# A change to a kernel

A Trainium2 kernel in raw Bass. Each change is traced through the code before it is run; then its result is given, and at the end why.

## The inputs

From the reference program:

~~~python
D_MODEL = 1024
BATCH = 1
SEQ = 512
DEPTH = 1
MEM_LEN = 256
CONV_W = 512
CONV_WIDTH = 3
ATT_HEADS = 8
ATT_DH = 64
ATT_W = ATT_HEADS * ATT_DH
MOBA_BLOCK = 256
MOBA_TOPK = 3
Q_CHUNK = 16
MEM_HEADS = 4
MEM_DH = 128
MEM_W = MEM_HEADS * MEM_DH
NUM_BUCKETS = 32
MAX_EXACT = NUM_BUCKETS // 2
MAX_DISTANCE = 1024
D_FF = 2816
FFN_CONV_WIDTH = 3
N_BRANCHES = 3
RMS_EPS = 1e-6
NEG = -1e30
IN_SPLITS = [CONV_W, CONV_W, CONV_W, ATT_W, ATT_W, ATT_W, MEM_W, D_MODEL, D_MODEL, D_MODEL]
IN_COLS = sum(IN_SPLITS)
IN_OFFSETS = list(np.cumsum(IN_SPLITS)[:-1])
SSD_EXPAND = 2
SSD_D_INNER = SSD_EXPAND * D_MODEL
SSD_HEAD_DIM = 64
SSD_N_HEADS = SSD_D_INNER // SSD_HEAD_DIM
SSD_N_GROUPS = 4
SSD_D_STATE = 128
SSD_CONV = 4
SSD_CHUNK = 128
SSD_CONV_DIM = SSD_D_INNER + 2 * SSD_N_GROUPS * SSD_D_STATE
ATT_HEAD_DIM = 64
ATT_N_HEADS = D_MODEL // ATT_HEAD_DIM
ATT_N_KV = 4
ATT_WINDOW = 128
ATT_BLOCK = 128
ATT_SCALE = ATT_HEAD_DIM ** -0.5
ROPE_THETA = 500000.0
MOE_TOP_K = 2
def setup_inputs(seed=0):
    out = dict(first_inputs(seed))
    for name, value in second_inputs(seed + 1).items():
        if name != "x":
            out[name + "_2"] = value
    return out
def setup_inputs(seed=0):
    import zlib
    import numpy as np
    out = dict(_drawn_inputs(seed))
    spreads = {}
    factors = {'g_mem': 5.799,
     'b_gate': 8.0,
     'ffn_conv_b': 5.062,
     'norm1_g_2': 5.168,
     'conv_b_2': 4.745,
     'ssd_norm_g_2': 6.269,
     'q_norm_g_2': 8.0,
     'k_norm_g_2': 8.0,
     'sinks_2': 64.0,
     'norm2_g_2': 4.455,
     'b_router_group_2': 8.0,
     'b_router_expert_2': 8.0,
     'd_skip_2': 32.673}
    for name, (base, spread) in spreads.items():
        noise = np.random.default_rng([zlib.crc32(name.encode()), seed]).standard_normal(out[name].shape)
        drawn = base * np.exp(spread * noise) if base else spread * noise
        out[name] = __import__('jax').numpy.asarray(drawn.astype(out[name].dtype))
    for name, factor in factors.items():
        out[name] = (out[name] * factor).astype(out[name].dtype)
    return out
~~~

## The kernel

This version passes the check below. Parts that the changes do not touch are left out, as marked.

~~~python
import math
from contextlib import ExitStack
import numpy as np
import concourse.bass as bass
from concourse import mybir
F32 = mybir.dt.float32
F32R = mybir.dt.float32r
BF16 = mybir.dt.bfloat16
I32 = mybir.dt.int32
ACT = mybir.ActivationFunctionType
ALU = mybir.AluOpType
AX = mybir.AxisListType.X
# ... lines 13 to 31 left out
    at, out = 0, {}
# ... lines 33 to 39 left out
class Chunk:
    def __init__(self, name, half, kind):
        self.name, self.half, self.kind = name, half, kind
        self.place, self.slot, self.free = None, None, ()
class Part:
    def __init__(self, key, chunk, off, width):
        self.key, self.chunk, self.off, self.width = key, chunk, off, width
        self.place, self.free = None, ()
def names(kind, *slots):
    return [Chunk(n, h, kind) for n in slots for h in range(2)]
def weight_plan(WRo, Fo):
    first = names("t", "q", "k", "v", "qm", "mk", "mv", "cc", "cv", "cb")
    for g, y in (("ga", "yconv"), ("gb", "yattn"), ("gc", "ymem")):
        for h in range(2):
            first += [Chunk(f"{g}{h}", 0, "t"), Chunk(y, h, "t"), Chunk(f"{g}{h}", 1, "t")]
    first += names("t", "out0", "out1", *(f"up{i}" for i in range(11)), *(f"down{i}" for i in range(5)))
    first += [Chunk("down5", 0, "t")] + names("t", "bm", "cm")
    second = []
    for g in range(4):
# ... lines 59 to 69 stand in the diff
        if name[0] == "y":
            return "acc", ("y", name[1:], 2 * j + 1)
        if name in ("v", "mv", "q0", "q1", "kv"):
            return ("acc", (name, 1 if name == "mv" else 3)) if j == 3 else ("w_read", p.key)
        if name[:3] == "out":
            return ("acc", ("out", 3, int(name[3]))) if j == 3 else ("w_read", p.key)
        if name[:2] == "oo":
# ... lines 77 to 82 stand in the diff
    chunks, parts, out_of = first + second + third + fourth, [], {}
    for c in chunks:
        c.parts = []
        if c.kind != "r":
            n, w = (2, 1024) if c.kind == "t" else (1, 2048)
            c.parts = [Part((c.name, n * c.half + j), c, w * j, w) for j in range(n)]
            out_of[c.name, c.half] = c.parts
    for c in chunks:
        if c.name[0] == "y":
# ... lines 92 to 104 stand in the diff
    for i, c in enumerate(early):
        c.slot, c.place = i % 2, WRo + 2048 * (i % 2)
        c.free = emptied(early[i - 2]) if i > 1 else ()
    ring = [len(early) % 2, (len(early) + 1) % 2, 2]
    thirds = [p for c in third for p in c.parts]
    for i, c in enumerate(fourth):
        c.slot = ring[i % 3]
# ... lines 112 to 116 left out
    ps = [p for p in parts if id(p.chunk) in firsts]
    for i, p in enumerate(ps):
        p.place = WRo + 4096 + 2048 * (i % 4)
        p.free = (read_by(ps[i - 4]),) if i > 3 else ()
# ... lines 121 to 124 left out
        p.free = (read_by(xs[i - 2] if i > 1 else ps[i - 4]),)
    zs = [p for c in second for p in c.parts if p.key[0][0] == "z"]
    for i, p in enumerate(zs):
        p.place = WRo + (12288 if i % 2 else 4096)
        p.free = (read_by(zs[i - 2]),) if i > 1 else (("acc", ("y", "mem", 7)) if i else ("acc", ("cm", 3)),)
# ... lines 130 to 139 stand in the diff
        p.free = (read_by(oos[i - 2]) if i > 1 else ("acc", ("ao" if i else "so", 7)),)
    return chunks, parts, order, {(c.name, c.half): i for i, c in enumerate(chunks)}
class Events:
# ... lines 143 to 149 left out
    def tick(self, name, key=0, by=1):
        self.n[name] = self.n.get(name, 0) + by
        if self.made:
            assert self.value[name, key] == self.n[name], (name, key)
            return self.sem(name), by
        assert (name, key) not in self.value, (name, key)
        self.value[name, key] = self.n[name]
        return None, by
    def at(self, name, key=0):
        return (self.sem(name), self.value[name, key]) if self.made else (name, 0)
# ... lines 160 to 165 left out
    def wait_ge(self, sem, value):
        if self.seen.get(id(sem), 0) < value:
            self.seen[id(sem)] = value
            self.i.wait_ge(sem, value)
class Banks:
    def __init__(self, n):
        self.n, self.of = n, {}
        self.restart()
    def restart(self):
        self.i, self.back = 0, [None] * self.n
    def take(self, key, back, at=None):
        k = self.i % self.n if at is None else at
        self.i += at is None
        was, self.back[k] = self.back[k], back
        self.of[key] = k
        return k, was
class Feed:
    def __init__(self, one):
        self.one, self.n = one, 0
    def upto(self, e, n):
        while self.n < n:
            self.one(e, self.n)
            self.n += 1
# ... lines 189 to 194 left out
def two_layers(nc, dram, out):
    ctx = ExitStack()
    with ctx:
# ... lines 198 to 200 left out
        at, tick = ev.at, ev.tick
# ... lines 202 to 207 left out
        Xo, HTo, MGo, GBo = alloc(4096), alloc(4096), alloc(4096), alloc(1024)
        WRo = alloc(16384)
        Fo = alloc(0)
        chunks, parts, PART, CHUNK = weight_plan(WRo, Fo)
# ... lines 212 to 221 left out
        PS = ctx.enter_context(nc.psum_tensor("PS", [128, 8, 512], F32))
        banks = Banks(8)
        def area(off, n):
            return AR[:, off:off + n]
        def rounded(off, n):
            if n > 512:
                return RF[off, n][:, :]
            return RF[off // 1024 * 1024, 1536][:, off % 1024:off % 1024 + n]
        def cut(ap, a):
            return ap.rearrange("p (a b) -> p a b", a=a)
        def ps(key):
            return PS[:, banks.of.get(key, 0), :]
        CP, CC, RR, WS = area(CPo, NCOL), area(CCo, NCS), area(RRo, NROW), area(WSo, 576)
        X, MG, GB = cut(area(Xo, 4096), 4), cut(area(MGo, 4096), 8), area(GBo, 1024)
        XN = cut(area(MGo, 4096), 4)
        HH, HL = ([rounded(o + 512 * k, 512) for k in range(8)] for o in (HTo, Xo))
        HL2 = [rounded(o + 512 * k, 512) for o in (Xo, MGo) for k in range(4)]
        MG2 = [area(o + 512 * k, 512) for o in (Xo + 2048, MGo + 2048) for k in range(4)]
        stat_at, stats = [0], {}
        def col(key, n):
            if key not in stats:
                stats[key] = stat_at[0]
                stat_at[0] += n
                assert stat_at[0] <= 560
            return AR[:, STo + stats[key]:STo + stats[key] + n]
# ... lines 247 to 253 left out
        def halves(name, j):
            p = parts[PART[name, j]]
            return rounded(p.place, p.width), rounded(p.place + p.width, p.width)
        def raw(name, u):
            return area(chunks[CHUNK[name, u]].place, 2048)
        ident, half = cc("ident"), cc("half")
# ... lines 260 to 283 left out
        YB = cut(area(Fo + 13312, 4096), 8)
# ... lines 285 to 297 left out
        YT = cut(area(Fo + 12032, 8192), 16)
        SNG = cut(GB, 2)
# ... lines 300 to 304 left out
        h8 = lambda ap: ap.rearrange("p (h d) -> p h d", h=8)
        triu = cc("triu")
# ... lines 307 to 325 stand in the diff
        XB = cut(area(MGo, 2048), 2)
        XT = cut(area(MGo + 2048, 2048), 2)
        f = WRo + 32768
# ... lines 329 to 355 left out
        class Norm:
            def __init__(self, name, src, n, g, hi, lo, xn):
                self.name, self.src, self.n, self.g, self.hi, self.lo, self.xn = name, src, n, g, hi, lo, xn
            def ss(self, i):
                return col(("norm", self.name), self.n)[:, i:i + 1]
            def low(self, k):
                return "v_out", (self.name, "l", k) + ((1,) if self.lo is HL2 else ())
# ... lines 363 to 365 left out
        N3 = Norm("n3", X, 4, "norm1_g", HH, HL2, YB.rearrange("p (i a) c -> p i (a c)", a=2))
        CONV = {"bm": (16, BT), "cm": (20, CT)}
        GATES1 = (("conv", "ga", 0, "cl"), ("attn", "gb", 1, "ql"), ("mem", "gc", 2, "om"))
        def gate_free(n):
            if n < 2:
                return "bvec", 0
# ... lines 372 to 381 stand in the diff
                    b, was = banks.take((N.name, k), ("v_out", (N.name, "l", k)))
                    if was:
# ... lines 384 to 389 left out
            def product(o, ws, xs, start, stop):
                e.i.matmul(o, ws[0], xs[0], start=start, stop=False)
                e.i.matmul(o, ws[0], xs[1], start=False, stop=False)
                return e.i.matmul(o, ws[1], xs[0], start=False, stop=stop)
            def tile(name, j, N, back, n=512):
                b, was = banks.take((name, j), back)
                if was:
                    e.wait_ge(*at(*was))
                e.wait_ge(*at("w_lo", (name, j)))
                wh, wl = (cut(w, 8) for w in halves(name, j))
                for k in range(8):
                    e.wait_ge(*at(*N.low(k)))
                    m = product(PS[:, b, 0:n], (wh[:, k, :], wl[:, k, :]), (N.hi[k], N.lo[k]), k == 0, k == 7)
                m.then_inc(*tick("acc", (name, j)))
            def rows(name, N, n, back, between=None):
# ... lines 405 to 410 left out
                for u in range(4):
                    e.wait_ge(*at("w_lo", (name, u)))
                    wh, wl = (cut(w, 2) for w in halves(name, u))
                    for i in range(n):
                        c = slice(128 * i, 128 * i + 128)
                        for k in range(2):
                            kk = 2 * u + k
                            e.wait_ge(*at(*N.low(kk)))
# ... lines 419 to 421 left out
                            m.then_inc(*tick("acc", (name, i)))
                    if u < 3:
# ... lines 424 to 436 stand in the diff
                for i in range(4):
# ... lines 438 to 450 left out
            def first_tiles(name, N, back, bs):
                own = [bs[2, 0], bs[2, 1], bs[0, 0], bs[0, 1]]
                for hf in range(2):
# ... lines 454 to 456 left out
                    for j in range(4):
                        if hf == 0:
                            _, was = banks.take((name, j), back(j), own[j])
                            e.wait_ge(*at(*was))
                            e.wait_ge(*at("w_lo", (name, j)))
                        wh, wl = (cut(w, 8) for w in halves(name, j))
# ... lines 463 to 565 left out
            def branch_1(bi):
                y, gate, _, low = GATES1[bi]
                for k in range(8):
                    tile(f"{gate}{k // 4}", k % 4, N1, ("a_out", ("gate", 8 * bi + k)))
# ... lines 570 to 573 left out
                    wh, wl = (cut(w, 8) for w in halves("y" + y, k // 2))
# ... lines 575 to 580 left out
            def dense_1():
                for name in ("qm", "mk", "cc", "cv", "cb"):
                    for j in range(4):
# ... lines 584 to 590 left out
                        back = {"cv": ("v_out", ("cv", j)), "cb": ("v_out", ("ab", j))}
                        tile(name, j, N1, back.get(name, ("v_out" if j % 2 else "a_out", (name, j))))
# ... lines 593 to 595 left out
                tile(name, j, N3, ("v_out", ("cs", tix, 3)))
# ... lines 597 to 599 left out
                    tile(name, j, N1, ("v_out" if j % 2 else "a_out", (name, j)))
# ... lines 601 to 614 left out
            bs, free = pairs_of_banks("out")
            def out_row(i, h, u):
# ... lines 617 to 620 left out
                wh, wl = (cut(w, 2) for w in halves(f"out{h}", u))
# ... lines 622 to 645 left out
                    tile(f"up{s}", j, N2, ("v_out", ("uc", s, j, 2)))
            bs, free = pairs_of_banks("dn")
            def down_row(i, k):
                c = slice(128 * i, 128 * i + 128)
                wh, wl = halves(f"down{k // 4}", k % 4)
# ... lines 651 to 707 left out
            def gate_rows(g, c):
# ... lines 709 to 711 left out
                for k in range(8):
                    e.wait_ge(*at("w_lo", (f"z{g}", k // 4)))
                    wh, wl = (cut(w, 4) for w in halves(f"z{g}", k // 4))
# ... lines 715 to 717 left out
            for g in range(4):
# ... lines 719 to 739 left out
                for c in range(4):
# ... lines 741 to 743 left out
                    if c:
# ... lines 745 to 747 left out
                        e.i.matmul(PS[:, b, :], CT[:, g, tc], PV, start=True, stop=True).then_inc(*tick("acc", ("of", g, c)))
# ... lines 749 to 766 left out
                turn(3, 2)
                turn(3, 3)
# ... lines 769 to 793 stand in the diff
                    e.wait_ge(*at(*was))
                    for i in range(4):
                        e.wait_ge(*at("v_out", ("qr", i)))
                        m = e.i.transpose(PS[:, b, 128 * i:128 * i + 128], QKf[:, i, 128 * t:128 * t + 128], ident)
                    m.then_inc(*tick("acc", ("qt", t)))
                def scores(p):
                    for half_ in range(2):
# ... lines 801 to 805 left out
                        e.wait_ge(*at("a_out", ("qt", 6)))
                        e.wait_ge(*at("v_out", ("qt", 7)))
# ... lines 808 to 815 left out
                        m.then_inc(*tick("acc", ("s2", p, half_)))
                scores(0)
                yield
                for p in range(8):
# ... lines 820 to 838 left out
                    for n in range(4):
                        srcs = [(0, 0)] if n == 0 else [(n - 1, 128 + 256 * (n - 1)), (n, 256 + 256 * (n - 1))]
                        for u, (kb, o) in enumerate(srcs):
                            for q in range(2):
                                kv = 2 * (p // 4) + q
                                m = e.i.matmul(PS[64 * q:64 * q + 64, b, 128 * n:128 * n + 128],
                                               VV2[:, kb, 64 * kv:64 * kv + 64], LB[:, (2 * p + q) % 4, o:o + 128],
# ... lines 846 to 858 stand in the diff
                    b, was = banks.take(("oo", i, h), ("v_out", ("oo", "m", i, h)))
                    bs[i, h] = b
                    e.wait_ge(*at(*was))
            def last(i, h, u, k0=0, k1=8):
                c = slice(128 * i, 128 * i + 128)
                e.wait_ge(*at("w_lo", (f"oo{h}", u)))
                wh, wl = (cut(w, 8) for w in halves(f"oo{h}", u))
# ... lines 866 to 890 left out
            for u in range(2):
                for i in range(4):
                    m = last(i, 0, u)
                if u == 0:
                    m.then_inc(*tick("w_read", ("oo0", 0)))
# ... lines 896 to 1005 left out
        def vector(e):
            def one_lo(e, n):
                p = parts[n]
                e.wait_ge(*at("w_hi", p.key))
                src = area(p.chunk.place + p.off, p.width)
                e.i.tensor_tensor(rounded(p.place + p.width, p.width), src, rounded(p.place, p.width).bitcast(F32), ALU.subtract).then_inc(
                    *tick("w_lo", p.key))
            lows = Feed(one_lo)
# ... lines 1014 to 1030 left out
                    e.i.tensor_copy(dst[:, j, 0:n], ps((name, j))[:, 0:n]).then_inc(*tick("v_out", (name, j)))
# ... lines 1032 to 1059 left out
                        e.i.tensor_scalar(Pi, Pi, rs[:, i:i + 1], None, ALU.mult).then_inc(*tick("v_out", ("p1", h, i)))
# ... lines 1061 to 1068 left out
                        e.i.tensor_scalar(nq, nq, 128.0 ** -0.5, None, ALU.mult).then_inc(*tick("v_out", ("mm", h, q)))
# ... lines 1070 to 1106 left out
            def branch_1(bi):
                y, gate, _, _ = GATES1[bi]
# ... lines 1109 to 1167 left out
                    e.i.tensor_scalar(AT[:, j, :], CCB[:, j, :], c[2], None, ALU.mult).then_inc(*tick("v_out", ("a2", j)))
# ... lines 1169 to 1195 left out
            def norm_add(st, N, gains, first):
# ... lines 1197 to 1200 left out
                    e.i.scalar_tensor_tensor(out=cut(N.xn[:, i, :], 2), in0=PS[:, k:k + 2, :], scalar=col((st, "ss", i), 1),
                                             in1=cut(GB, 2), op0=ALU.mult, op1=ALU.mult).then_inc(*tick("v_out", (st, "m", i)))
# ... lines 1203 to 1205 left out
                    e.i.tensor_tensor(X[:, i, :], X[:, i, :], N.xn[:, i, :], ALU.add).then_inc(*tick("v_out", (st, "x", i)))
                def low(j):
                    lows.upto(e, PART[first, j] + 1)
# ... lines 1209 to 1279 left out
                        e.i.tensor_tensor(y, YB[:, (4 * s + j - 2) % 8, :], y, ALU.mult).then_inc(*tick("v_out", ("fm", k)))
                        e.wait_ge(*at("a_out", ("fh", k)))
                        e.i.tensor_tensor(FL[k], y, FH[k].bitcast(F32), ALU.subtract).then_inc(*tick("v_out", ("fl", k)))
# ... lines 1283 to 1288 left out
                e.i.tensor_tensor(WDL, WD, WDH.bitcast(F32), ALU.subtract).then_inc(*tick("v_out", "wdl"))
# ... lines 1290 to 1301 left out
            e.i.tensor_scalar(DT, DT, 0.0, None, ALU.max).then_inc(*tick("v_out", "dmx"))
            e.wait_ge(*at("v_out", "dmx"))
            e.i.tensor_tensor(DT, DT, DA, ALU.add).then_inc(*tick("v_out", "dt"))
            na = col("na", 32)
            e.wait_ge(*at("a_out", "na"))
            e.i.tensor_scalar(na, na, -1.0, None, ALU.mult).then_inc(*tick("v_out", "na"))
# ... lines 1308 to 1327 left out
                e.i.tensor_tensor(t1, t1, ZB[:, c % 2, :], ALU.mult).then_inc(*tick("v_out", ("fz", g, c)))
# ... lines 1329 to 1393 left out
                        e.i.tensor_tensor(h8(t1), h8(ps(("of", g, c))), b4(EXA, c, g), ALU.mult).then_inc(
                            *tick("v_out", ("of", g, c)))
# ... lines 1396 to 1401 left out
                            e.i.tensor_tensor(h8(PV), h8(PV), b4(CDE, c, g), ALU.mult).then_inc(*tick("v_out", ("pd", g, c)))
# ... lines 1403 to 1414 left out
                    e.i.tensor_tensor(t1, t1, T2, ALU.add).then_inc(*tick("v_out", ("t1", g, c)))
# ... lines 1416 to 1429 left out
            e.i.tensor_copy(pf, IA[:, 0:4]).then_inc(*tick("v_out", "pf"))
# ... lines 1431 to 1435 left out
            e.i.tensor_scalar(R2, R1, 1.0 / (2 * math.pi), 12582912.0, ALU.mult, ALU.add).then_inc(*tick("v_out", "r2"))
            e.wait_ge(*at("v_out", "r2"))
            e.i.tensor_scalar(R2, R2, 12582912.0, None, ALU.subtract).then_inc(*tick("v_out", "r3"))
# ... lines 1439 to 1446 left out
            e.i.tensor_scalar(R1, R1, math.pi - 1e-6, -math.pi + 1e-6, ALU.min, ALU.max).then_inc(*tick("v_out", "ang"))
            e.wait_ge(*at("a_out", "cos"))
            e.i.tensor_tensor(COS, COS, COS, ALU.mult).then_inc(*tick("v_out", "c2"))
            e.wait_ge(*at("v_out", "c2"))
            e.i.tensor_scalar(COS, COS, -2.0, 1.0, ALU.mult, ALU.add).then_inc(*tick("v_out", "cos"))
            for u in range(4):
                ahead("q1", u)
            for u in range(4):
                lows.upto(e, min(PART["kv", u] + 4, PART["gs0", 0]))
            for i in range(4):
# ... lines 1457 to 1480 stand in the diff
                                      ALU.mult).then_inc(*tick("v_out", ("q1s", i)))
# ... lines 1482 to 1494 left out
                    e.i.tensor_tensor(va, q2, si, ALU.mult).then_inc(*tick("v_out", ("ra", i)))
                    e.i.tensor_tensor(vb, q1, si, ALU.mult).then_inc(*tick("v_out", ("rb", i)))
                    e.i.tensor_tensor(vc, q2, ci, ALU.mult).then_inc(*tick("v_out", ("rc", i)))
                    e.wait_ge(*at("v_out", ("rb", i)))
                    e.i.tensor_tensor(q1, q1, ci, ALU.mult).then_inc(*tick("v_out", ("rd", i)))
# ... lines 1500 to 1507 stand in the diff
                        *tick("v_out", ("qt", t)))
                def maxima(pos):
                    L, nm = LB[:, pos % 4, :], col(("nm2", pos), 4)
                    for half_ in range(2):
                        lo_, hi_ = (0, 384) if half_ == 0 else (384, 896)
                        e.wait_ge(*at("acc", ("s2", pos // 2, half_)))
                        e.wait_ge(*at("mask2"))
                        if pos > 3:
                            e.wait_ge(*at("acc", ("o2", pos // 2 - 2)))
                        else:
                            e.wait_ge(*at("v_out", ("qr", 3)))
                        e.i.scalar_tensor_tensor(out=L[:, lo_:hi_], in0=ps(("s2", pos, half_))[:, 0:hi_ - lo_], scalar=0.125,
                                                 in1=MKo[:, lo_:hi_], op0=ALU.mult, op1=ALU.add).then_inc(
                            *tick("v_out", ("lg2", pos, half_)))
                    e.wait_ge(*at("v_out", ("lg2", pos, 1)))
                    e.i.tensor_reduce(nm[:, 0:1], L[:, 0:128], AX, ALU.max).then_inc(*tick("v_out", ("ma", pos)))
                    e.i.tensor_reduce(nm[:, 1:4], m3(L[:, 128:896]), AX, ALU.max).then_inc(*tick("v_out", ("mb", pos)))
# ... lines 1525 to 1530 left out
                    e.i.tensor_tensor(rs, rs, nm, ALU.add).then_inc(*tick("v_out", ("rt", pos)))
# ... lines 1532 to 1534 left out
                    e.i.tensor_scalar(L[:, 0:128], L[:, 0:128], rs[:, 0:1], None, ALU.mult).then_inc(*tick("v_out", ("pa", pos)))
# ... lines 1536 to 1540 left out
                for p in range(8):
# ... lines 1542 to 1544 left out
                    yield
                    if p < 7:
# ... lines 1547 to 1561 stand in the diff
                e.wait_ge(*at("acc", ("ao", k)))
                e.i.tensor_tensor(GT2[:, g, :], GT2[:, g, :], ps(("ao", k)), ALU.mult).then_inc(*tick("v_out", ("gm2", n)))
                e.wait_ge(*at("v_out", ("gm2", n)))
                e.i.tensor_tensor(MG2[k], MG2[k], GT2[:, g, :], ALU.add).then_inc(*tick("v_out", ("ga2", n)))
                e.wait_ge(*at("a_out", ("gh2", k)))
                e.i.tensor_tensor(G2[1][k], MG2[k], G2[0][k].bitcast(F32), ALU.subtract).then_inc(*tick("v_out", ("gl2", k)))
# ... lines 1568 to 1575 left out
            def first(name, i, vals, mx, rev, mask, oh, add=None):
                e.i.tensor_reduce(mx, vals, AX, ALU.max).then_inc(*tick("v_out", (name + "m", i)))
# ... lines 1578 to 1581 left out
                e.i.tensor_reduce(ix[:, i:i + 1], mask, AX, ALU.max).then_inc(*tick("v_out", (name + "i", i)))
# ... lines 1583 to 1611 left out
                e.i.tensor_tensor(V16[:, i, :], O1[:, i, :], O2[:, i, :], ALU.add).then_inc(*tick("v_out", ("v16", i)))
            def value(j, O, B):
                e.i.tensor_tensor(B, O, bc(VAL[:, 4 * j:4 * j + 4], 64), ALU.mult).then_inc(*tick("v_out", ("value", j)))
# ... lines 1615 to 1622 left out
            e.i.tensor_scalar(VAL, IA[:, 96:104], -4096.0, None, ALU.add).then_inc(*tick("v_out", "val"))
# ... lines 1624 to 1635 left out
                e.i.tensor_reduce(sl, MK1, AX, ALU.add).then_inc(*tick("v_out", ("rank", j)))
# ... lines 1637 to 1645 left out
            e.i.tensor_scalar(IA[:, 128:160], IA[:, 16:48], 1, None, ALU.logical_shift_right).then_inc(*tick("v_out", "tok"))
            gs = col("gs", 4)
# ... lines 1648 to 1774 left out
        def scalar(e):
# ... lines 1776 to 1783 left out
            highs = Feed(one_hi)
# ... lines 1785 to 1849 left out
            def branch_1(bi):
                y, gate, bias, _ = GATES1[bi]
# ... lines 1852 to 2030 left out
            def gates(g, c):
# ... lines 2032 to 2035 left out
            for g in range(4):
# ... lines 2037 to 2053 left out
                e.i.activation(BR, cut(ps(("br", g)), 4), ACT.Copy).then_inc(*tick("a_out", ("br", g)))
# ... lines 2055 to 2075 left out
            for s, name in enumerate(("q0", "q1")):
# ... lines 2077 to 2079 left out
                for i in range(4):
                    e.wait_ge(*at("acc", (name, i)))
                    e.i.activation(QKf[:, i, 512 * s:512 * s + 512], ps((name, i)), ACT.Copy).then_inc(
# ... lines 2083 to 2110 stand in the diff
                        *tick("a_out", ("qt", t)))
                def exps(pos):
                    L = LB[:, pos % 4, :]
                    nm, rs = col(("nm2", pos), 4), col(("rs2", pos), 4)
# ... lines 2115 to 2124 left out
                for p in range(8):
# ... lines 2126 to 2129 left out
                    for pos in (2 * p, 2 * p + 1):
                        for half_ in range(2):
                            lo_, n_ = (0, 3) if half_ == 0 else (384, 4)
                            e.wait_ge(*at("acc", ("tt2", pos)))
# ... lines 2134 to 2142 stand in the diff
                e.wait_ge(*at("acc", ("o2", 7)))
                e.i.activation(G2[0][k], MG2[k], ACT.Copy).then_inc(*tick("a_out", ("gh2", k)))
            for u in range(4):
                highs.upto(e, min(PART["oo0", 0] + u + 2, len(parts)))
            def squared_3(i):
                e.wait_ge(*at("v_out", ("oo", "m", i, 1)))
                e.wait_ge(*at("acc", ("gt1", 3)))
                e.i.activation(XR[i] if i < 3 else SQ3, X[:, i, :], ACT.Square, accum_out=col("ss3", 4)[:, i:i + 1]).then_inc(
                    *tick("a_out", ("s3", i)))
            def turned_row(i):
                for hf in range(2):
                    e.wait_ge(*at("acc", ("hr", i, hf)))
                    e.wait_ge(*at("v_out", ("gl2", 7)))
                    e.i.activation(HR[:, 4 * hf:4 * hf + 4, 128 * i:128 * i + 128], cut(ps(("hr", i, hf)), 4),
                                   ACT.Copy).then_inc(*tick("a_out", ("hr", i, hf)))
            def scaled_3(i):
                e.wait_ge(*at("p_out", ("r3", i)))
                e.wait_ge(*at("acc", ("oo", 3, 0)))
                e.i.activation(XR[i] if i < 3 else SQ3, X[:, i, :], ACT.Copy, scale=col("ss3", 4)[:, i:i + 1]).then_inc(
# ... lines 2162 to 2177 left out
            e.i.activation(col("v2", 4), col("v2", 4), ACT.Exp).then_inc(*tick("a_out", "v2e"))
            def turned_rows(blk):
# ... lines 2180 to 2183 left out
                e.i.activation(xt[:, 4:8, :], cut(ps(("xt", blk, 1)), 4), ACT.Copy).then_inc(*tick("a_out", ("xt", blk, 1)))
# ... lines 2185 to 2522 left out
        def _(e):
            sync(Engine(e))
        @block.gpsimd
        def _(e):
            pool(Engine(e))
        @block.scalar
        def _(e):
            scalar(Engine(e))
        @block.tensor
        def _(e):
# ... lines 2533 to 2658 left out
~~~

## The check

Each version is built for the chip and then run in the instruction-level simulator with its race detector on. The run must end, and the outputs must be finite and agree with the reference within bounds. A version can fail by a data race, a semaphore race, a deadlock, NaN or inf, wrong values, a read of memory that it has not written, or a refusal by the build. The simulator fills memory that was never written with NaN and refuses most reads of bytes that still belong to an earlier tile.

## Change 1, to the kernel above

~~~diff
--- before.py
+++ after.py
@@ -59,11 +59,11 @@
         for h in range(2):
             second += [Chunk(f"xs{g}", h, "t"), Chunk(f"z{g}", h, "z")]
     third = names("t", "q0", "q1", "kv")
-    fourth = []
+    fourth = [Chunk("gs0", 0, "t"), Chunk("so0", 0, "r"), Chunk("gs0", 1, "t"), Chunk("so0", 1, "r"), Chunk("so1", 0, "r"),
+              Chunk("gs1", 0, "t"), Chunk("so1", 1, "r"), Chunk("so2", 0, "r"), Chunk("gs1", 1, "t"), Chunk("so2", 1, "t")]
+    fourth += names("t", "so3")
     for s in range(4):
-        fourth += [Chunk(f"gs{s // 2}", s % 2, "t"), Chunk(f"so{s}", 0, "r"), Chunk(f"so{s}", 1, "r")]
-    for s in range(4):
-        fourth += [Chunk(f"gt{s // 2}", s % 2, "t"), Chunk(f"ao{s // 2}", s % 2, "r")]
+        fourth += [Chunk(f"gt{s // 2}", s % 2, "t"), Chunk(f"ao{s // 2}", s % 2, "t")]
     fourth += names("z", "oo0", "oo1")
     def read_by(p):
         name, j = p.key
@@ -77,6 +77,10 @@
             return ("acc", ("oo", 3, int(name[2]))) if j == 1 else ("w_read", p.key)
         if name[:4] == "down":
             return ("acc", ("dn", 3, 1)) if p.key == ("down5", 1) else ("w_read", p.key)
+        if name[:2] == "so":
+            return ("acc", ("so", 2 * int(name[2]) + j // 2)) if j % 2 else ("w_read", p.key)
+        if name[:2] == "ao":
+            return "acc", ("ao", 4 * int(name[2]) + j)
         if name[0] == "z":
             return "acc", ("zt", int(name[1]), 3)
         return "acc", p.key
@@ -92,13 +96,15 @@
             g = {"yconv": "ga", "yattn": "gb", "ymem": "gc"}[c.name] + str(c.half)
             (a, b), (y, z), (d, e) = out_of[g, 0], c.parts, out_of[g, 1]
             parts += [a, y, b, d, z, e]
-        elif c.name[:2] not in ("ga", "gb", "gc"):
+        elif c.name[:2] == "ao":
+            (a, b), (y, z) = out_of["gt" + c.name[2], c.half], c.parts
+            parts += [a, y, b, z]
+        elif c.name[:2] not in ("ga", "gb", "gc", "gt"):
             parts += c.parts
     order = {p.key: i for i, p in enumerate(parts)}
     def emptied(c):
         if c.kind == "r":
-            return (("acc", ("so", 2 * int(c.name[2]) + c.half)),) if c.name[0] == "s" else (
-                ("acc", ("ao", 4 * int(c.name[2]) + 2 * c.half + 1)),)
+            return (("acc", ("so", 2 * int(c.name[2]) + c.half)),)
         return ("w_hi", c.parts[-1].key), ("w_lo", c.parts[-1].key)
     early = first + second + third
     firsts = {id(c) for c in first}
@@ -130,10 +136,10 @@
     for i, p in enumerate(thirds):
         p.place = WRo + 4096 + 2048 * ((i + 2) % 4)
         p.free = (read_by(thirds[i - 4] if i > 3 else xs[i - 2] if i < 2 else zs[-1]),)
-    gates = [p for c in fourth for p in c.parts if p.key[0][0] == "g"]
-    for i, p in enumerate(gates):
+    lasts = [p for p in parts if p.key[0][:2] in ("gs", "so", "gt", "ao")]
+    for i, p in enumerate(lasts):
         p.place = WRo + 6144 + 2048 * ((i + 1) % 3)
-        p.free = (read_by(gates[i - 3] if i > 2 else thirds[(8, 9, 11)[i]]),)
+        p.free = (read_by(lasts[i - 3] if i > 2 else thirds[(8, 9, 11)[i]]),)
     oos = [p for c in fourth for p in c.parts if p.key[0][0] == "o"]
     for i, p in enumerate(oos):
         p.place = Fo - 4096 if i % 2 else Fo + 12032
@@ -307,19 +313,25 @@
         f = Fo - 4096
         QKf = cut(area(f, 5120), 4)
         QK = area(f, 5120).rearrange("p (i h d) -> p i h d", i=4, h=20)
-        OT = cut(area(f, 4096), 8)
         QT2 = cut(area(f + 5120, 4096), 8)
         KT2 = cut(area(f + 9216, 1024), 2)
         VV2 = cut(area(f + 10240, 1024), 4)
         LB = cut(area(f + 11264, 3584), 4)
         MKo = area(f + 14848, 896)
         COS, SIN, R1, R2 = (area(f + 15744 + 32 * i, 32) for i in range(4))
-        TA, TB, TC = (area(f + 13056 + 160 * i, 160) for i in range(3))
-        SQ = area(f + 11264, 1280)
-        GT2 = SNG
+        TA, TB, TC = (area(f + 13824 + 160 * i, 160) for i in range(3))
+        SQ = cut(area(f + 11264, 2560), 2)
+        OH, OL = ([rounded(o + 512 * k, 512) for k in range(8)] for o in (f + 5120, f))
+        YH_AT = [(Fo, ("acc", ("qt", 7))), (Fo + 512, ("acc", ("qt", 7))), (GBo, ("v_out", ("fn", 3, 3))),
+                 (GBo + 512, ("v_out", ("fn", 3, 3))), (f + 9216, ("acc", ("s2", 7, 1))), (f + 9728, ("acc", ("s2", 7, 1))),
+                 (f + 14848, ("v_out", ("lg2", 15, 1))), (f + 15360, ("v_out", ("lg2", 15, 1)))]
+        YH_AT += [(f + 10240 + 512 * d, ("acc", ("o2", 7))) for d in range(8)]
+        YH = [rounded(o, 512) for o, _ in YH_AT]
+        YL = [rounded(Fo + 12032 + 512 * d, 512) for d in range(16)]
+        GT2 = cut(area(Fo + 19200, 1024), 2)
         m3 = lambda ap: ap.rearrange("p (n k) -> p n k", k=256)
-        G2 = ([rounded(Fo + 1024 + 512 * k, 512) for k in range(8)],
-              [rounded(Fo + 5120 + 512 * k, 512) for k in range(8)])
+        G2 = ([rounded(Fo + 5120 + 512 * k, 512) for k in range(8)],
+              [rounded(o, 512) for o in [Fo, Fo + 512] + [Fo + 9216 + 512 * k for k in range(5)] + [WRo + 10240]])
         HR = MG
         GUs = [WRo + 4096 * k for k in range(5)] + [HTo]
         DNs = [WRo + 20480 + 2048 * k for k in range(6)]
@@ -372,10 +384,7 @@
             m = n - 2
             return "v_out", ("gm" if m < 8 else "ga", m)
         def gate2_free(n):
-            if n < 2:
-                return "v_out", ("fn", 3, 3)
-            m = n - 2
-            return "v_out", ("gm2" if m < 8 else "ga2", m)
+            return ("v_out", ("ga2", n - 2)) if n > 9 else ("acc", ("so", 7))
         def tensor(e):
             def turned(N, consts=False):
                 for k in range(8):
@@ -424,13 +433,6 @@
                         m.then_inc(*tick("w_read", (name, u)))
                     if u == 1 and between:
                         between()
-            def plain(key, w, kt, c, src, back):
-                b, was = banks.take(key, back)
-                if was:
-                    e.wait_ge(*at(*was))
-                for k in range(kt):
-                    m = e.i.matmul(PS[:, b, :], w[:, k, c:c + 128], src[:, k, :], start=k == 0, stop=k == kt - 1)
-                m.then_inc(*tick("acc", key))
             def pairs_of_banks(st):
                 banks.i += banks.i % 2
                 bs, was = {}, {}
@@ -769,25 +771,59 @@
             rows("q0", N3, 4, lambda i: ("a_out", ("q0", i)), last_turned)
             rows("q1", N3, 4, lambda i: ("a_out", ("q1", i)))
             rows("kv", N3, 4, lambda i: ("v_out", ("v2", i)))
-            def dense_2():
-                for k in range(8):
-                    tile(f"gs{k // 4}", k % 4, N3, ("a_out", ("gate2", k)))
-                    yield
+            def gate_tile(k, us):
+                name, j = f"gs{k // 4}", k % 4
+                if us[0] == 0:
+                    b, was = banks.take((name, j), ("a_out", ("gate2", k)))
+                    e.wait_ge(*at(*was))
+                    e.wait_ge(*at("w_lo", (name, j)))
+                b = banks.of[name, j]
+                wh, wl = (cut(w, 8) for w in halves(name, j))
+                for u in us:
+                    for q in range(4 * u, 4 * u + 4):
+                        e.wait_ge(*at(*N3.low(q)))
+                        m = product(PS[:, b, :], (wh[:, q, :], wl[:, q, :]), (N3.hi[q], N3.lo[q]), q == 0, q == 7)
+                if us[-1] == 1:
+                    m.then_inc(*tick("acc", (name, j)))
+            def raw_tile(k, u):
+                if u == 0:
                     b, was = banks.take(("so", k), ("v_out", ("gm2", k)))
                     e.wait_ge(*at(*was))
                     c = CHUNK[f"so{k // 2}", k % 2]
                     e.wait_ge(*at(f"w_in{chunks[c].slot}", c))
                     e.wait_ge(*at("a_out", ("yt", 3, 3)))
-                    w = cut(raw(f"so{k // 2}", k % 2), 16)
-                    for d in range(16):
-                        m = e.i.matmul(PS[:, b, :], w[:, d, :], YT[:, d, :], start=d == 0, stop=d == 15)
-                        if d == 7:
-                            yield
+                b = banks.of["so", k]
+                w = cut(raw(f"so{k // 2}", k % 2), 16)
+                for d in range(8 * u, 8 * u + 8):
+                    m = e.i.matmul(PS[:, b, :], w[:, d, :], YT[:, d, :], start=d == 0, stop=d == 15)
+                if u == 1:
                     m.then_inc(*tick("acc", ("so", k)))
-                    yield
+            def dense_2():
+                gate_tile(0, (0, 1))
+                yield
+                raw_tile(0, 0)
+                yield
+                raw_tile(0, 1)
+                yield
+                gate_tile(1, (0, 1))
+                yield
+                gate_tile(2, (0, 1))
+                yield
+                for k in range(1, 5):
+                    raw_tile(k, 0)
+                    yield
+                    raw_tile(k, 1)
+                    yield
+                    gate_tile(k + 2, (0,))
+                    yield
+                    gate_tile(k + 2, (1,))
+                    yield
+                gate_tile(7, (0,))
+                yield
+                gate_tile(7, (1,))
+                yield
             def attention_2():
                 for i in range(4):
-                    yield
                     yield
                 for t in (8, 0, 1, 2, 3, 9, 4, 5, 6, 7):
                     b, was = banks.take(("qt", t), ("v_out" if t % 2 else "a_out", ("qt", t)))
@@ -846,13 +882,30 @@
                                                start=u == 0, stop=u == len(srcs) - 1)
                     m.then_inc(*tick("acc", ("o2", p)))
             zipped(dense_2(), attention_2())
+            for k in range(5, 8):
+                b, was = banks.take(("so", k), ("v_out", ("gm2", k)))
+                e.wait_ge(*at(*was))
+                for u in range(2):
+                    slot, j = f"so{k // 2}", 2 * (k % 2) + u
+                    e.wait_ge(*at("w_lo", (slot, j)))
+                    wh, wl = (cut(w, 8) for w in halves(slot, j))
+                    for q in range(8):
+                        d = 8 * u + q
+                        e.wait_ge(*at("v_out", ("yl", d)))
+                        m = product(PS[:, b, :], (wh[:, q, :], wl[:, q, :]), (YH[d], YL[d]), d == 0, d == 15)
+                    if u == 0:
+                        m.then_inc(*tick("w_read", (slot, j)))
+                m.then_inc(*tick("acc", ("so", k)))
             for k in range(8):
                 tile(f"gt{k // 4}", k % 4, N3, ("a_out", ("gate2", 8 + k)))
-                c = CHUNK[f"ao{k // 4}", k % 4 // 2]
-                e.wait_ge(*at(f"w_in{chunks[c].slot}", c))
-                e.wait_ge(*at("v_out", ("o2", 7)))
-                w = cut(raw(f"ao{k // 4}", k % 4 // 2)[:, 1024 * (k % 2):1024 * (k % 2) + 1024], 8)
-                plain(("ao", k), w, 8, 0, OT, ("v_out", ("gm2", 8 + k)))
+                b, was = banks.take(("ao", k), ("v_out", ("gm2", 8 + k)))
+                e.wait_ge(*at(*was))
+                e.wait_ge(*at("w_lo", (f"ao{k // 4}", k % 4)))
+                wh, wl = (cut(w, 8) for w in halves(f"ao{k // 4}", k % 4))
+                for p in range(8):
+                    e.wait_ge(*at("v_out", ("o2", p)))
+                    m = product(PS[:, b, :], (wh[:, p, :], wl[:, p, :]), (OH[p], OL[p]), p == 0, p == 7)
+                m.then_inc(*tick("acc", ("ao", k)))
             bs = {}
             for i in range(4):
                 for h in range(2):
@@ -1457,24 +1510,49 @@
                 e.wait_ge(*at("acc", ("kv", i)))
                 e.i.tensor_copy(QKf[:, i, 1024:1280], ps(("kv", i))[:, 0:256]).then_inc(*tick("v_out", ("k2", i)))
                 e.i.tensor_copy(VV2[:, i, :], ps(("kv", i))[:, 256:512]).then_inc(*tick("v_out", ("v2", i)))
+            def ahead2(name, j, n=3):
+                lows.upto(e, min(PART[name, j] + n, PART["oo0", 0]))
+            def gated_rows(k):
+                e.wait_ge(*at("a_out", ("gate2", k)))
+                e.wait_ge(*at("acc", ("so", k)))
+                e.i.tensor_tensor(MG2[k], MG2[k], ps(("so", k)), ALU.mult).then_inc(*tick("v_out", ("gm2", k)))
+            def branch_low(d):
+                e.wait_ge(*at("a_out", ("yh", d)))
+                e.wait_ge(*at("acc", ("so", 4)))
+                e.i.tensor_tensor(YL[d], YT[:, d, :], YH[d].bitcast(F32), ALU.subtract).then_inc(*tick("v_out", ("yl", d)))
             def dense_2():
-                for k in range(8):
-                    ahead2(f"gs{k // 4}", k % 4)
-                    yield
-                    yield
-                    e.wait_ge(*at("a_out", ("gate2", k)))
-                    e.wait_ge(*at("acc", ("so", k)))
-                    e.i.tensor_tensor(MG2[k], GT2[:, k % 2, :], ps(("so", k)), ALU.mult).then_inc(
-                        *tick("v_out", ("gm2", k)))
-                    yield
-            def ahead2(name, j):
-                lows.upto(e, min(PART[name, j] + 3, PART["oo0", 0]))
+                ahead2("gs0", 0, 2)
+                yield
+                yield
+                yield
+                ahead2("gs0", 1, 2)
+                yield
+                ahead2("gs0", 2, 2)
+                gated_rows(0)
+                yield
+                for k in range(1, 5):
+                    n = k + 2
+                    yield
+                    gated_rows(k)
+                    yield
+                    ahead2(f"gs{n // 4}", n % 4, 2)
+                    yield
+                    if k == 4:
+                        for d in range(4):
+                            branch_low(d)
+                    yield
+                ahead2("gs1", 3, 2)
+                for d in range(4, 8):
+                    branch_low(d)
+                yield
+                yield
             def attention_2():
-                for i in range(4):
+                def summed(i):
+                    e.wait_ge(*at("a_out", ("qs", i)))
+                    e.i.tensor_reduce(col(("qs", i), 20), SQ[:, i % 2, :].rearrange("p (h d) -> p h d", h=20), AX,
+                                      ALU.add).then_inc(*tick("v_out", ("qs", i)))
+                def turned_by(i):
                     ss = col(("qs", i), 20)
-                    e.wait_ge(*at("a_out", ("qs", i)))
-                    e.i.tensor_reduce(ss, SQ.rearrange("p (h d) -> p h d", h=20), AX, ALU.add).then_inc(
-                        *tick("v_out", ("qs", i)))
                     e.wait_ge(*at("p_out", ("qr", i)))
                     e.wait_ge(*at("a_out", ("q1", i)))
                     e.i.tensor_tensor(QK[:, i, :, :], QK[:, i, :, :], ss.unsqueeze(2).to_broadcast([128, 20, 64]),
@@ -1500,8 +1578,18 @@
                     e.wait_ge(*at("v_out", ("rd", i)))
                     e.i.tensor_tensor(q1, q1, va, ALU.subtract).then_inc(*tick("v_out", ("re", i)))
                     e.i.tensor_tensor(q2, vb, vc, ALU.add).then_inc(*tick("v_out", ("qr", i)))
-                    yield
-                    yield
+                summed(0)
+                summed(1)
+                turned_by(0)
+                yield
+                summed(2)
+                turned_by(1)
+                yield
+                summed(3)
+                turned_by(2)
+                yield
+                turned_by(3)
+                yield
                 for t in (1, 3, 9, 5, 7):
                     e.wait_ge(*at("acc", ("qt", t)))
                     e.i.tensor_copy(QT2[:, t, :] if t < 8 else KT2[:, t - 8, :], ps(("qt", t))).then_inc(
@@ -1547,15 +1635,24 @@
                         shares(2 * p + 2)
                         shares(2 * p + 3)
                     yield
-                    e.wait_ge(*at("acc", ("o2", p)))
-                    e.i.tensor_copy(OT[:, p, :], ps(("o2", p))).then_inc(*tick("v_out", ("o2", p)))
+                    e.wait_ge(*at("a_out", ("oh", p)))
+                    e.i.tensor_tensor(OL[p], ps(("o2", p)), OH[p].bitcast(F32), ALU.subtract).then_inc(
+                        *tick("v_out", ("o2", p)))
             zipped(dense_2(), attention_2())
+            ahead2("so2", 2, 2)
+            for d in range(8, 16):
+                branch_low(d)
+            for k in range(5, 8):
+                for u in range(2):
+                    ahead2(f"so{k // 2}", 2 * (k % 2) + u)
+                gated_rows(k)
             e.wait_ge(*at("wsmall"))
             e.i.tensor_tensor(WR72, WR72, cp("norm2_g", 0, 8).unsqueeze(2).to_broadcast([128, 8, 72]), ALU.mult).then_inc(
                 *tick("v_out", "wrg"))
             for k in range(8):
                 n, g = 8 + k, k % 2
                 ahead2(f"gt{k // 4}", k % 4)
+                ahead2(f"ao{k // 4}", k % 4)
                 e.wait_ge(*at("a_out", ("gate2", n)))
                 if k == 7:
                     lows.upto(e, PART["oo0", 0] + 1)
@@ -2083,28 +2180,64 @@
                         *tick("a_out", (name, i)))
             for u in range(4):
                 highs.upto(e, min(PART["kv", u] + 4, PART["gs0", 0]))
-            def ahead2(name, j):
-                highs.upto(e, min(PART[name, j] + 3, PART["oo0", 0]))
-            def gate(name, k, n):
-                ahead2(name, k % 4)
+            def ahead2(name, j, n=3):
+                highs.upto(e, min(PART[name, j] + n, PART["oo0", 0]))
+            def gate(name, k, n, dst):
                 e.wait_ge(*at("acc", (name, k % 4)))
-                e.wait_ge(*at(*gate2_free(n)))
-                e.i.activation(GT2[:, n % 2, :], ps((name, k % 4)), ACT.Sigmoid).then_inc(*tick("a_out", ("gate2", n)))
+                if n > 7:
+                    e.wait_ge(*at(*gate2_free(n)))
+                e.i.activation(dst, ps((name, k % 4)), ACT.Sigmoid).then_inc(*tick("a_out", ("gate2", n)))
+            def gate_s(k):
+                gate(f"gs{k // 4}", k, k, MG2[k])
+            def branch_high(d):
+                e.wait_ge(*at(*YH_AT[d][1]))
+                e.wait_ge(*at("a_out", ("yt", 3, 3)))
+                e.i.activation(YH[d], YT[:, d, :], ACT.Copy).then_inc(*tick("a_out", ("yh", d)))
             def dense_2():
-                for k in range(8):
-                    gate(f"gs{k // 4}", k, k)
-                    yield
-                    yield
-                    yield
+                ahead2("gs0", 0, 2)
+                yield
+                gate_s(0)
+                yield
+                yield
+                ahead2("gs0", 1, 2)
+                yield
+                gate_s(1)
+                ahead2("gs0", 2, 2)
+                gate_s(2)
+                yield
+                for k in range(1, 5):
+                    n = k + 2
+                    yield
+                    yield
+                    ahead2(f"gs{n // 4}", n % 4, 2)
+                    if k == 4:
+                        for d in range(4):
+                            branch_high(d)
+                    yield
+                    gate_s(n)
+                    if k == 4:
+                        for d in range(4, 8):
+                            branch_high(d)
+                    yield
+                ahead2("gs1", 3, 2)
+                yield
+                gate_s(7)
+                yield
             def attention_2():
-                for i in range(4):
+                def squared_q(i):
                     e.wait_ge(*at("v_out", ("k2", i)))
-                    if i:
-                        e.wait_ge(*at("v_out", ("qs", i - 1)))
+                    if i > 1:
+                        e.wait_ge(*at("v_out", ("qs", i - 2)))
                     e.wait_ge(*at("a_out", ("q1", i)))
-                    e.i.activation(SQ, QKf[:, i, :], ACT.Square).then_inc(*tick("a_out", ("qs", i)))
-                    yield
-                    yield
+                    e.i.activation(SQ[:, i % 2, :], QKf[:, i, :], ACT.Square).then_inc(*tick("a_out", ("qs", i)))
+                squared_q(0)
+                squared_q(1)
+                yield
+                squared_q(2)
+                yield
+                squared_q(3)
+                yield
+                yield
                 for t in (8, 0, 2, 4, 6):
                     e.wait_ge(*at("acc", ("qt", t)))
                     e.i.activation(QT2[:, t, :] if t < 8 else KT2[:, t - 8, :], ps(("qt", t)), ACT.Copy).then_inc(
@@ -2134,9 +2267,19 @@
                             e.i.activation(LB[:, pos % 4, lo_:lo_ + 128 * n_], ps(("tt2", pos, half_))[:, 0:128 * n_],
                                            ACT.Copy).then_inc(*tick("a_out", ("pt2", pos, half_)))
                     yield
+                    e.wait_ge(*at("acc", ("o2", p)))
+                    e.i.activation(OH[p], ps(("o2", p)), ACT.Copy).then_inc(*tick("a_out", ("oh", p)))
             zipped(dense_2(), attention_2())
+            ahead2("so2", 2, 2)
+            for d in range(8, 16):
+                branch_high(d)
+            for k in range(5, 8):
+                for u in range(2):
+                    ahead2(f"so{k // 2}", 2 * (k % 2) + u)
             for k in range(8):
-                gate(f"gt{k // 4}", k, 8 + k)
+                ahead2(f"gt{k // 4}", k % 4)
+                ahead2(f"ao{k // 4}", k % 4)
+                gate(f"gt{k // 4}", k, 8 + k, GT2[:, k % 2, :])
                 if k == 7:
                     highs.upto(e, PART["oo0", 0] + 1)
                 e.wait_ge(*at("v_out", ("ga2", 8 + k)))
~~~

### Trace

1. Hunks in diff order.
   - `weight_plan`: `fourth` becomes gs/so interleaved. `so2` half 1, `so3` and `ao*` become "t" chunks. `read_by` gains `so` and `ao`. Parts go gt, ao, gt, ao. `lasts` replaces `gates` over three places.
   - Areas: `OT` goes; `OH`, `OL`, `YH`, `YL` are new; `SQ` doubles; `TA..TC`, `GT2`, `G2` move.
   - `gate2_free` is cut to n > 7; `plain` goes.
   - Tensor: `gate_tile`, `raw_tile`, a new `dense_2`, split products for so 5..7 and ao.
   - Vector and scalar: `gated_rows`, `branch_low`, `branch_high`, gates into `MG2[k]`, the first four attention sections reshaped, `OH`/`OL`.

2. Chunk ring. `fourth` is 0 gs0h0, 1 so0h0, 2 gs0h1, 3 so0h1, 4 so1h0, 5 gs1h0, 6 so1h1, 7 so2h0, 8 gs1h1, 9 so2h1, 10–11 so3, 12 gt0h0, 13 ao0h0, and so on. The slot is `ring[i % 3]`. The fill waits of lines 112–116 are left out; on the slot ring, chunk i follows chunk i-3. Chunk 4 needs so 0, 6 needs so 1, 7 needs so 2, 9 needs so 3, 10 needs so 4. Chunk 5 needs gs0 part 3 split, and 8 needs gs1 part 1 split. Tensor order is g0 r0 g1 g2 r1 g3 r2 g4 r3 g5 r4 g6 g7, so each need is earlier than its use.

3. Part places. `lasts` numbers gs 0..7, so2 (2,3) = 8,9, so3 = 10..13, gt/ao = 14..29. Part 0 sits at WRo+8192, where thirds 8 sat; part 1 at WRo+10240 (thirds 9); part 2 at WRo+6144 (thirds 11). The triple (8,9,11) fits. Does any `ahead2` wait on a later read? Part 3 waits for acc gs0 0. Part 11 waits for `w_read` (so2,2), ticked at u == 0 of k = 5. Part 13 waits for (so3,0), and part 15 for (so3,2). In the gt loop, part 17+2k waits for acc gt k, whose own part 14+2k was split one trip earlier; for k = 0 the trip k = 7 of the so loop reaches part 15. No cycle.

4. Section counts. Tensor `dense_2` has 5 + 16 + 2 = 23 yields. Scalar has 5 + 16 + 2, vector the same. The opening of `attention_2` has four yields on all three engines. At s4, vector lows part 3 and then waits so 0; scalar does gate 1, part 3, gate 2; tensor gate 2 needs only part 2, lowed at s3. The fourteen or so bank takes of tensor attention s4 then find gate2 0..2 and gm2 0 released by dense work that precedes attention on those engines.

5. Do split tiles hold a bank too long? `gate_tile(k + 2, (0,))` takes a bank and one attention section follows before the second half. The earlier raw tile also spanned one section, and gate 2 no longer straddles the transposes. The take count inside lines 820–838 is left out. The printed keys, s2 four, tt2 four and o2 one per pair, spread over about two sections, stay under eight in one.

6. `SQ` runs Fo+7168..9728; `TA..TC` run Fo+9728..10208. They are disjoint. `squared_q(2)` writes half 0 after `("qs", 0)`, reduced in vector's first section; i = 3 waits for qs 1. `LB` writes for pos ≤ 3 wait for `("qr", 3)`, later than every SQ and TA read.

7. `OH[p]` is `QT2[p]`. It is written after acc (o2,p), later on the in-order tensor queue than scores(p). The Trainium skill's TensorE page says matmuls start and complete in program order. `OL[p]` fills Fo-4096..Fo, the old q/k rows. It follows `("oh", p)`, past all the transposes. It reads one PSUM tensor and one SBUF tensor, which is legal, and the scalar read of that bank is ordered ahead by `a_out`. If the bank is released by v_out (o2,p), that covers both reads; the take itself is left out.

8. `YH`. d 0,1 at Fo..Fo+1024 wait for qt 7, the last transpose in the printed order. d 2,3 use GB after fn 3 3. d 4,5 are KT2 after s2 7 half 1. d 6,7 cover Fo+10752..11776, MKo (896) plus the rope columns (128), after lg2 15 1. d 8..15 cover VV2 and LB up to Fo+10240 after o2 7. Can scalar at s20 wait for lg2 15 1 in a circle? Vector forms it in pair p = 6, near s17 or s18, without needing yh; vector's own wait for yh 4..7 comes at s21. It closes.

9. `YL[d]` overwrites `YT[:, d, :]` exactly, after acc so 4, the last raw reader, and after yh d. so 5..7 wait for each `yl`. Part u of slot `so{k//2}`, j = 2*(k%2)+u, holds eight 128-wide pieces, d = 8u..8u+7, matching the old cut into 16. Loader lines are left out.

10. Gate into `MG2[k]` with no free wait: what was there? Scalar's own yt 3 3 work precedes it and depends on fn 3 3, and acc gs waits for every `N3.low`. That puts the writes behind the layer's scan. `gated_rows` waits for both gate2 and so before multiplying in place. The new `GT2` at Fo+19200..20224 is YL 14,15; n = 8,9 wait for so 7, and n > 9 wait for ga2 n-2.

11. `oos` 0 enters Fo+12032..16128 after so 7, and `oos` 1 enters Fo-4096..Fo after ao 7: the last readers of YL and OL. They do not meet GT2.

12. `G2[0]` at Fo+5120..9216 and `G2[1]` at Fo and Fo+9216..11776 overlie YH and LB; the last piece of `G2[1]` is at WRo+10240. Each write follows ga2 8+k, hence ao k, hence so 7. WRo+10240 holds part 28 (gt1 3), read before ao 7, and `G2[1][7]` is written after ao 7. Could the expert weights at `GUs[2]` = WRo+8192..12288 arrive before the oo products read it? Those DMA waits are left out. The same holds for router scratch from Fo+16384 against GT2. No printed line shows a clash.

13. The forecast is a pass. The riskiest new access in the printed lines is `YL` written over YT, closed by `e.wait_ge(*at("acc", ("so", 4)))` and the wait for `yh`. The remaining risk is in unseen loads near WRo+10240 and Fo+19200, which would show as a data race.

Verdict before the run: it passes the check (chance of passing: 72 in 100).

### Result

The version passed the check. It also gave the right result on a Trainium2 chip.

## Why change 1 passed

A near version deadlocked:

~~~text
DeadlockException: Deadlock detected!
simulate(): machine quiescent with 55 timeline(s) still parked — deadlock:
  core 0 I-1007: parked on SemWait { wait: SyncWait { sync_type: semaphore, id: 132, ant_name: Some("s_v_out"), wait_mode: sem_ge_imm, wait_value: Some(824), wait_reg: None }, receive_overhead_ns: 35 }
  core 0 I-14740: parked on SemWait { wait: SyncWait { sync_type: semaphore, id: 117, ant_name: Some("s_acc"), wait_mode: sem_ge_imm, wait_value: Some(366), wait_reg: None }, receive_overhead_ns: 7 }
[cut]
~~~

From that version to this one:

~~~diff
--- before.py
+++ after.py
@@ -314,5 +314,4 @@
         QKf = cut(area(f, 5120), 4)
         QK = area(f, 5120).rearrange("p (i h d) -> p i h d", i=4, h=20)
-        OT = cut(area(f, 4096), 8)
         QT2 = cut(area(f + 5120, 4096), 8)
         KT2 = cut(area(f + 9216, 1024), 2)
@@ -2205,9 +2204,8 @@
                 gate_s(1)
                 ahead2("gs0", 2, 2)
+                gate_s(2)
                 yield
                 for k in range(1, 5):
                     n = k + 2
-                    if k == 1:
-                        gate_s(2)
                     yield
                     yield
~~~

The place most easily broken is the bank rotation at the transposes. On the tensor queue the takes run gs0 0, so 0, gs0 1, gs0 2, then transposes 8, 0, 1, 2, 3, 9, 4, 5, 6, 7. With `Banks(8)`, the eighth take after gs0 2 is transpose 5, so it waits for `("gate2", 2)`. Transpose 6 is issued after it.

On the scalar queue, the fifth attention section copies t = 8, 0, 2, 4, 6 and so waits for acc (qt, 6). Here `gate_s(2)` stands after `ahead2("gs0", 2, 2)` and before the yield, ahead of those copies. Its input needs only part 2, split one section earlier, so the gate completes and transpose 5 gets its bank.

The near version ran `gate_s(2)` at `if k == 1:`, after that yield. Scalar then waited for transpose 6, while tensor held transpose 5 for gate 2: a cycle. The message names no pair. The wait on `s_acc` at 366 is likely vector's wait for transpose 5, and the wait on `s_v_out` at 824 likely follows from the stall. The rule comes from the code: a bank's release must be issued ahead of any wait on work queued behind the take that needs that bank. The removed `OT` view has no part in it.

The trace in hindsight. Step 4 decided it: "gate2 0..2 and gm2 0 released by dense work that precedes attention". Recounted, transposes 3, 9, 4 and 5 retake the banks of gs0 0, so 0, gs0 1 and gs0 2, so the statement holds, though the step does not name transpose 5 or the copy of transpose 6. The "no longer" in step 5 has no ground: the printed code before the change issued each gs tile whole. Step 13 names `YL` over YT as the riskiest access; the near version broke at the banks instead. Steps 2, 5, 7, 9 and 12 rest partly on left-out lines, as does step 8's section for lg2 15. The simulator pass settles, for the simulator, the doubts about the expert weights near WRo+10240 and the router scratch; on the chip only a right result is reported.

To carry over. When interleaved sections on several engines share rotating PSUM banks, list the takes in order. For each reused bank, check that the engine releasing it does so before it waits for anything the producer issues after that take.
